# A change to a kernel

A Trainium2 kernel in Tile for eight cores. Each change is traced through the code before it is run; then its result is given, and at the end why.

## The inputs

From the reference program:

~~~python
D_MODEL = 1024
BATCH = 1
SEQ = 256
DEPTH = 2
N_MIXERS = 2
DIFF_HEAD_DIM = 64
DIFF_HEADS = D_MODEL // (2 * DIFF_HEAD_DIM)
MOBA_HEAD_DIM = 64
MOBA_HEADS = D_MODEL // MOBA_HEAD_DIM
MOBA_BLOCK = 256
MOBA_TOPK = 3
Q_BLOCK = 128
MOBA_Q_CHUNK = 16
D_FF = 2816
N_EXPERTS = 8
TOP_K_EXPERTS = 2
D_EXPERT = 3584
NORM_EPS = 1e-6
SUBLN_EPS = 1e-5
N_DIFF_LAYERS = (DEPTH + 1) // 2
N_MOBA_LAYERS = DEPTH // 2
kernel_name = 'hybrid_diffattn_moba_moe_trunk'
_drawn_inputs = setup_float32
def setup_float32(seed: int = 0) -> dict:
    key = jax.random.key(0)
    ks = jax.random.split(key, 18)
    D = D_MODEL
    nrm = jax.random.normal
    return {
        'x': nrm(ks[0], (BATCH, SEQ, D), jnp.float32),
        'norm_mix': 1.0 + 0.02 * nrm(ks[1], (DEPTH, D), jnp.float32),
        'norm_ffn': 1.0 + 0.02 * nrm(ks[2], (DEPTH, D), jnp.float32),
        'diff_w_qkv': nrm(ks[3], (N_DIFF_LAYERS, D, 3 * D), jnp.float32) * D ** -0.5,
        'diff_w_o': nrm(ks[4], (N_DIFF_LAYERS, D, D), jnp.float32) * D ** -0.5,
        'diff_lambda': 0.1 * nrm(ks[5], (N_DIFF_LAYERS, 4, DIFF_HEAD_DIM), jnp.float32),
        'diff_subln': 1.0 + 0.02 * nrm(ks[6], (N_DIFF_LAYERS, 2 * DIFF_HEAD_DIM), jnp.float32),
        'moba_w_qkv': nrm(ks[7], (N_MOBA_LAYERS, D, 3 * D), jnp.float32) * D ** -0.5,
        'moba_w_o': nrm(ks[8], (N_MOBA_LAYERS, D, D), jnp.float32) * D ** -0.5,
        'ffn_w_gate': nrm(ks[9], (N_DIFF_LAYERS, D, D_FF), jnp.float32) * D ** -0.5,
        'ffn_w_up': nrm(ks[10], (N_DIFF_LAYERS, D, D_FF), jnp.float32) * D ** -0.5,
        'ffn_w_down': nrm(ks[11], (N_DIFF_LAYERS, D_FF, D), jnp.float32) * D_FF ** -0.5,
        'moe_router': nrm(ks[12], (N_MOBA_LAYERS, D, N_EXPERTS), jnp.float32) * D ** -0.5,
        'moe_w_gate': nrm(ks[13], (N_MOBA_LAYERS, N_EXPERTS, D, D_EXPERT), jnp.float32) * D ** -0.5,
        'moe_w_up': nrm(ks[14], (N_MOBA_LAYERS, N_EXPERTS, D, D_EXPERT), jnp.float32) * D ** -0.5,
        'moe_w_down': nrm(ks[15], (N_MOBA_LAYERS, N_EXPERTS, D_EXPERT, D), jnp.float32) * D_EXPERT ** -0.5,
        'final_norm': 1.0 + 0.02 * nrm(ks[16], (D,), jnp.float32),
    }
def setup_float32(seed=0):
    import zlib
    import numpy as np
    out = dict(_drawn_inputs(seed))
    spreads = {}
    factors = {}
    for name, (base, spread) in spreads.items():
        noise = np.random.default_rng([zlib.crc32(name.encode()), seed]).standard_normal(out[name].shape)
        drawn = base * np.exp(spread * noise) if base else spread * noise
        out[name] = __import__('jax').numpy.asarray(drawn.astype(out[name].dtype))
    for name, factor in factors.items():
        out[name] = (out[name] * factor).astype(out[name].dtype)
    return out
def setup_inputs():
    return {k: jnp.asarray(v).astype(jnp.bfloat16) for k, v in setup_float32(0).items()}
~~~

## The kernel

This version passes the check below.

~~~python
import math
import numpy as np
import concourse.bass as bass
from concourse import mybir
BF = mybir.dt.bfloat16
F16 = mybir.dt.float16
F32 = mybir.dt.float32
I32 = mybir.dt.int32
U32 = mybir.dt.uint32
OP = mybir.AluOpType
AF = mybir.ActivationFunctionType
AX = mybir.AxisListType
GROUPS = [list(range(8))]
ALL = ("core_a", "core_b", "hbm")
NEG = -1.0e30
LAM_INIT = 0.8 - 0.6 * math.exp(0.0)
def input_shard_spec():
    return {
        "diff_w_o": (None, ALL, None),
        "moba_w_o": (None, ALL, None),
        "ffn_w_gate": (None, None, ALL),
        "ffn_w_up": (None, None, ALL),
        "ffn_w_down": (None, ALL, None),
        "moe_w_gate": (None, None, None, "hbm"),
        "moe_w_up": (None, None, None, "hbm"),
        "moe_w_down": (None, None, "hbm", None),
    }
def _alibi_table():
    t = np.zeros((8, 2, 3, 256), np.float16)
    pos = np.arange(256, dtype=np.float64)
    s8 = 2.0 ** (-8.0 * np.arange(1, 9) / 8)
    s16 = 2.0 ** (-8.0 * np.arange(1, 17) / 16)
    for c in range(8):
        for j, s in enumerate((s8[c], s16[2 * c], s16[2 * c + 1])):
            v = s * pos
            hi = v.astype(np.float16)
            t[c, 0, j] = hi
            t[c, 1, j] = (v - hi.astype(np.float64)).astype(np.float16)
    return t.reshape(8, 2, 768)
def kernel(tc, ins, outs):
    nc = tc.nc
    V, S, T, G = nc.vector, nc.scalar, nc.tensor, nc.gpsimd
    pid = nc.sync.partition_id()
    alibi = nc.inline_tensor(_alibi_table(), name="alibi_rows")
    own = np.stack([np.arange(8) // 2, 7 - np.arange(8) // 2], 1).astype(np.float32)
    pidt = nc.inline_tensor(np.repeat(own[:, None, :], 128, axis=1), name="own_experts")
    def after(dma, inst):
        tc.add_manual_dep(
            dma.ins,
            inst.ins.name,
            mybir.DependencyInfo(mybir.DependencyClass.Sync, mybir.DependencyReason.DATA),
            reason="load order",
        )
    def load(out, in_, gate=None):
        d = nc.sync.dma_start(out=out, in_=in_)
        if gate is not None:
            after(d, gate)
        return d
    with tc.sbuf_pool(name="main", bufs=1) as P:
        wg = P.tile([128, 2, 8, 1792], BF, name="wg")
        wu = P.tile([128, 2, 8, 1792], BF, name="wu")
        wd0 = P.tile([128, 14, 1024], BF, name="wd0")
        with tc.sbuf_pool(name="ov", bufs=1) as OV, tc.sbuf_pool(name="hp", bufs=1) as H, tc.sbuf_pool(name="ep", bufs=1) as E, tc.sbuf_pool(name="small", bufs=1) as Q:
            x = OV.tile([128, 2, 1024], BF, name="x", offset=0)
            u0 = OV.tile([128, 8, 256], F16, name="u0", offset=4096)
            wq0 = OV.tile([128, 8, 384], BF, name="wq0", offset=8192)
            wfg = OV.tile([128, 8, 352], F16, name="wfg", offset=14336)
            wfu = OV.tile([128, 8, 352], F16, name="wfu", offset=14336 + 5632)
            wo0 = OV.tile([128, 1024], BF, name="wo0", offset=25600)
            wfd = H.tile([128, 3, 1024], BF, name="wfd", offset=0)
            wq1 = H.tile([128, 8, 384], F16, name="wq1", offset=6144)
            wo1 = H.tile([128, 1024], BF, name="wo1", offset=12288)
            _body(nc, tc, ins, outs, V, S, T, G, pid, alibi, pidt, after, load, P, OV, H, E, Q, locals())
def _body(nc, tc, ins, outs, V, S, T, G, pid, alibi, pidt, after, load, P, OV, H, E, Q, L):
    wg, wu, wd0 = L["wg"], L["wu"], L["wd0"]
    x, u0, wq0, wfg, wfu, wo0 = L["x"], L["u0"], L["wq0"], L["wfg"], L["wfu"], L["wo0"]
    wfd, wq1, wo1 = L["wfd"], L["wq1"], L["wo1"]
    def C(shape, dt, name):
        return P.tile(shape, dt, name=name)
    zb = C([128, 256], BF, "zb")
    V.memset(zb[:], 0.0)
    onesb = C([128, 128], BF, "onesb")
    V.memset(onesb[:], 1.0)
    kb = C([128, 3, 256], F16, "kb")
    G.memset(kb[:], 0.0)
    eps5 = C([128, 1], F32, "eps5")
    eps6 = C([128, 1], F32, "eps6")
    V.memset(eps5[:], 1e-5)
    V.memset(eps6[:], 1e-6)
    load(x[:, 0, :], ins["x"][0][0:128, :])
    S.dma_start(out=x[:, 1, :], in_=ins["x"][0][128:256, :])
    grow = E.tile([32, 128], BF, name="grow", offset=8192)
    S.dma_start(out=grow[0:16, :], in_=ins["norm_mix"].rearrange("j (k p) -> (j k) p", p=128))
    S.dma_start(out=grow[16:32, :], in_=ins["norm_ffn"].rearrange("j (k p) -> (j k) p", p=128))
    lamr = E.tile([128, 256], BF, name="lamr", offset=2048)
    S.dma_start(out=lamr[:], in_=ins["diff_lambda"].rearrange("a b c -> (a b c)").partition_broadcast(128))
    subl = C([128, 1], BF, "subl")
    S.dma_start(out=subl[:], in_=ins["diff_subln"].rearrange("a p -> p a"))
    dsl = bass.ds(pid * 128, 128)
    def qkv_load(dst, w, which):
        for j in which:
            load(
                dst[:, :, j * 128 : (j + 1) * 128],
                w[:, bass.ds(pid * 128 + j * 1024, 128)].rearrange("(k p) f -> p k f", p=128),
            )
    qkv_load(wq0[:], ins["diff_w_qkv"][0], (0,))
    load(kb[0:2, :, :].rearrange("p a b -> p (a b)"), alibi[bass.ds(pid, 1), :, :].rearrange("a p f -> (a p) f"))
    qkv_load(wq0[:], ins["diff_w_qkv"][0], (1, 2))
    load(wo0[:], ins["diff_w_o"][0])
    pidc = C([128, 2], F32, "pidc")
    load(pidc[:], pidt[bass.ds(pid, 1), :, :].rearrange("a p f -> (a p) f"))
    xr = OV.tile([128, 2, 128], BF, name="xr", offset=28160)
    load(wfg[:].bitcast(BF), ins["ffn_w_gate"][0].rearrange("(k p) f -> p k f", p=128))
    load(wfu[:].bitcast(BF), ins["ffn_w_up"][0].rearrange("(k p) f -> p k f", p=128))
    load(wfd[:, 0:2, :], ins["ffn_w_down"][0][0:256].rearrange("(k p) f -> p k f", p=128))
    load(wfd[0:96, 2, :], ins["ffn_w_down"][0][256:352])
    wr = C([128, 8, 8], F16, "wr")
    wrr = E.tile([8, 1024], BF, name="wrr", offset=8192)
    load(wrr[:], ins["moe_router"][0].rearrange("(k p) e -> k (p e)", p=128))
    gfb = C([128, 128], BF, "gfb")
    for n in range(2):
        load(gfb[:, 64 * n : 64 * n + 64], ins["final_norm"][bass.ds(pid * 64 + 512 * n, 64)].partition_broadcast(128))
    e0 = nc.sync.snap(pid // 2)
    ex = (bass.ds(e0, 1), bass.ds(nc.sync.snap(7 - e0), 1))
    WG = [ins["moe_w_gate"][0, e].rearrange("a (k p) f -> p (a k) f", p=128) for e in ex]
    WU = [ins["moe_w_up"][0, e].rearrange("a (k p) f -> p (a k) f", p=128) for e in ex]
    WD = [ins["moe_w_down"][0, e].rearrange("a (k p) f -> p (a k) f", p=128) for e in ex]
    queue = []
    def enqueue(o, i):
        queue.append((o, i))
    def more(n, gate):
        for _ in range(min(n, len(queue))):
            o, i = queue.pop(0)
            load(o, i, gate)
    for j in range(3):
        src = ins["moba_w_qkv"][0][:, bass.ds(pid * 128 + j * 1024, 128)].rearrange("(k p) f -> p k f", p=128)
        for h in range(2):
            k = slice(4 * h, 4 * h + 4)
            enqueue(wq1[:, k, j * 128 : (j + 1) * 128].bitcast(BF), src[:, k, :])
    enqueue(wo1[:], ins["moba_w_o"][0])
    for e in range(2):
        for c in range(7):
            c = slice(c * 256, (c + 1) * 256)
            for sb, dr in ((wg, WG), (wu, WU)):
                for k in (slice(0, 4), slice(4, 8)):
                    enqueue(sb[:, e, k, c], dr[e][:, k, c])
    ebase = C([128, 2], F32, "ebase")
    V.memset(ebase[:], math.e)
    m05 = C([128, 2], F32, "m05")
    V.memset(m05[:], -0.5)
    idb = C([128, 128], BF, "idb")
    id16 = C([128, 128], F16, "id16")
    idf = C([128, 128], F32, "idf")
    for id_ in (idb, id16, idf):
        G.affine_select(id_[:], onesb[:], pattern=[[1, 128]], compare_op=OP.is_equal, fill=0.0, base=0, channel_multiplier=-1)
    mneg = C([128, 128], BF, "mneg")
    G.memset(mneg[:], 0.0)
    G.affine_select(mneg[:], mneg[:], pattern=[[-1, 128]], compare_op=OP.is_ge, fill=NEG, base=0, channel_multiplier=1)
    e16 = C([128, 128], F16, "e16")
    G.memset(e16[:], 0.0)
    G.memset(e16[0:2, :], 1.0)
    G.tensor_copy(xr[:], x[:, :, bass.ds(G.snap(G.partition_id() * 128), 128)])
    qT = C([128, 256], F16, "qT")
    vz = E.tile([128, 2, 2, 128], F16, name="vz", offset=11264)
    iot = C([128, 256], F16, "iot")
    ut = C([128, 128], BF, "ut")
    m1024 = C([128, 128], BF, "m1024")
    meanb = C([128, 1], BF, "meanb")
    gate = C([128, 1], F32, "gate")
    V.memset(vz[:], 0.0)
    V.memset(meanb[:], 1.0 / 1024.0)
    def late_constants():
        G.iota(iot[:], pattern=[[1, 256]], base=-1024, channel_multiplier=0, allow_small_or_imprecise_dtypes=True)
        G.affine_select(ut[:], onesb[:], pattern=[[1, 128]], compare_op=OP.is_gt, fill=0.0, base=0, channel_multiplier=-1)
        G.tensor_scalar(out=m1024[:], in0=idf[:], scalar1=-1024.0, scalar2=None, op0=OP.mult)
    def rcols(ms, eps, name):
        r = Q.tile([128, 2], F32, name=name)
        if eps is not None:
            t = Q.tile([128, 2], F32, name=name + "t")
            G.tensor_scalar(out=t[:], in0=ms, scalar1=eps, scalar2=None, op0=OP.add)
            ms = t[:]
        G.tensor_tensor(out=r[:], in0=ms, in1=m05[:], op=OP.pow)
        return r
    seen = C([1, 48], F16, "seen")
    probes = iter(range(48))
    class Section:
        def __init__(self, dsts):
            self.block = tc.collective(replica_groups=GROUPS, shared_outs=dsts, sems=len(dsts))
            self.cc = self.block.__enter__()
            self.sems = iter(self.cc.sems)
        def send(self, src, dst, probe, **kw):
            for p_ in probe:
                i_ = next(probes)
                G.tensor_copy(seen[:, i_ : i_ + 1], p_)
            r = next(self.sems)
            inc = self.cc.remote_dma_broadcast_einops(dst, src, remote_sem=r, **kw)
            return G.memset(gate[:], 0.0), (r, inc, dst)
        def gather(self, src, dst):
            sent, ticket = self.send(src, dst, [src[0:1, 0:1]], repeat="R p f -> S p R f")
            self.arrive(ticket)
            return sent
        def arrive(self, ticket):
            r, inc, dst = ticket
            self.cc.wait_inc(r, inc, acquire=[dst])
        def close(self):
            self.block.__exit__(None, None, None)
    def ebuf(name, off, pool=OV):
        return pool.tile([128, 8, 256], F16, name=name, offset=off)
    with tc.psum_pool(name="ps", bufs=7) as PS, tc.manual_schedule(engines={mybir.EngineType.PE, mybir.EngineType.Pool, mybir.EngineType.DVE, mybir.EngineType.Activation}):
        def bank(shape=(128, 512), dt=F32):
            return PS.tile(list(shape), dt, name="bank", tag="bank", bufs=7)
        wps = PS.tile([128, 512], F32, name="wps", tag="wps", bufs=1)
        def warm(n):
            for _ in range(n):
                T.matmul(wps[:, 0:256], lhsT=zb[:, 0:128], rhs=zb[:, 0:256], start=True, stop=True)
        def rdiag(rc):
            dg = E.tile([128, 2, 128], F16, name="dg", offset=10240)
            for t in range(2):
                V.tensor_scalar(out=dg[:, t, :], in0=id16[:], scalar1=rc[:, t : t + 1], scalar2=None, op0=OP.mult)
            return dg
        def rrow(dg):
            pr = bank()
            for t in range(2):
                T.matmul(pr[:, t * 128 : (t + 1) * 128], lhsT=onesb[:], rhs=dg[:, t, :], start=True, stop=True)
            rb = Q.tile([128, 256], F32, name="rb", tag="rb")
            S.copy(rb[:], pr[:, 0:256])
            return rb[:]
        def squares(hall, off):
            sq = OV.tile([128, 8, 256], BF, name="sq", offset=off)
            V.tensor_tensor(out=sq[:, 0:3, :], in0=hall[:, 0:3, :], in1=hall[:, 0:3, :], op=OP.mult)
            S.activation(sq[:, 5:8, :], hall[:, 5:8, :], AF.Square)
            V.tensor_tensor(out=sq[:, 3:5, :], in0=hall[:, 3:5, :], in1=hall[:, 3:5, :], op=OP.mult)
            return sq
        def means(sq, pr=None):
            pr = bank() if pr is None else pr
            for t in range(2):
                for k in range(8):
                    T.matmul(
                        pr[:, t : t + 1], lhsT=sq[:, k, t * 128 : (t + 1) * 128], rhs=meanb[:, 0:1],
                        start=(k == 0), stop=(k == 7),
                    )
            ms = Q.tile([128, 2], F32, name="ms", tag="ms", bufs=2)
            V.tensor_scalar(out=ms[:], in0=pr[:, 0:2], scalar1=1e-6, scalar2=None, op0=OP.add)
            return ms
        warm(8)
        ss0 = Q.tile([128, 2], F32, name="ss0")
        tab = Q.tile([128, 1], F32, name="tab")
        S.activation(tab[:], zb[:, 0:1], AF.Exp)
        pt = [bank([128, 2, 256], BF) for _ in range(4)]
        for t in range(2):
            junk = E.tile([128, 1024], BF, name="junk", offset=4096 + 2048 * t)
            S.activation(junk[:], x[:, t, :], AF.Square, scale=1.0 / 32.0, accum_out=ss0[:, t : t + 1])
            for k in range(8):
                T.transpose(pt[k // 2][:, k % 2, t * 128 : (t + 1) * 128], x[:, t, k * 128 : (k + 1) * 128], idb[:])
            if t == 0:
                pg = bank([128, 32], BF)
                T.transpose(pg[:, 0:32], grow[:], idb[0:32, 0:32])
                gT = C([128, 32], F32, "gT")
                V.tensor_copy(gT[:], pg[:, 0:32])
                warm(3)
        warm(6)
        for k in range(8):
            if k in (3, 5, 7):
                S.activation(u0[:, k, :], pt[k // 2][:, k % 2, :], AF.Copy, scale=gT[:, k : k + 1])
            else:
                V.tensor_scalar(out=u0[:, k, :], in0=pt[k // 2][:, k % 2, :], scalar1=gT[:, k : k + 1], scalar2=None, op0=OP.mult)
        rc0 = rcols(ss0[:], 1e-6, "rc0")
        dg0 = rdiag(rc0)
        lp = E.tile([128, 2, 64], F32, name="lp", offset=0)
        l4 = lamr[:].rearrange("p (a b c) -> p a b c", a=2, b=2)
        V.tensor_tensor(out=lp[:], in0=l4[:, :, 0, :], in1=l4[:, :, 1, :], op=OP.mult)
        ls = Q.tile([128, 2], F32, name="ls")
        V.tensor_reduce(out=ls[:], in_=lp[:], axis=AX.X, op=OP.add)
        le = Q.tile([128, 2], F32, name="le")
        S.activation(le[:], ls[:], AF.Exp)
        nlam = C([128, 1], F32, "nlam")
        V.tensor_tensor(out=nlam[:], in0=le[:, 1:2], in1=le[:, 0:1], op=OP.subtract)
        V.tensor_scalar(out=nlam[:], in0=nlam[:], scalar1=-LAM_INIT, scalar2=None, op0=OP.add)
        subs = C([128, 1], F32, "subs")
        V.tensor_scalar(out=subs[:], in0=subl[:], scalar1=1.0 - LAM_INIT, scalar2=None, op0=OP.mult)
        def fold(dst, src, gcol, act=False):
            for k in range(8):
                g = gT[:, gcol + k : gcol + k + 1]
                if act:
                    S.activation(dst[:, k, :], src[:, k, :], AF.Copy, scale=g)
                else:
                    V.tensor_scalar(out=dst[:, k, :], in0=src[:, k, :], scalar1=g, scalar2=None, op0=OP.mult)
        def project(hall, w, j, out):
            for k in range(8):
                T.matmul(out, lhsT=w[:, k, j * 128 : (j + 1) * 128], rhs=hall[:, k, :], start=(k == 0), stop=(k == 7))
        def parts(off):
            return OV.tile([128, 8, 2, 128], F16, name="fs", offset=off)
        def scaled(fs, pd, rc, order):
            for b in order:
                t, h = b // 2, b % 2
                d, src = fs[:, 4 * h : 4 * h + 4, t, :], pd[b][:].rearrange("p (n c) -> p n c", n=4)
                if b % 2:
                    S.activation(d, src, AF.Copy, scale=rc[t] if rc else 1.0)
                else:
                    V.tensor_scalar(out=d, in0=src, scalar1=rc[t] if rc else 1.0, scalar2=None, op0=OP.mult)
        def spread(sec, fs, fr, order):
            sent, ticket = sec.send(
                fs[:].rearrange("p s t c -> p s (t c)"), fr[:].rearrange("p r t c -> p r (t c)"),
                [fs[0:1, 4 * (b % 2), b // 2, 0:1] for b in order], rearrange="R p S f -> S p R f",
            )
            sec.arrive(ticket)
            return sent
        def frbuf(off):
            return OV.tile([128, 8, 2, 128], F16, name="fr", offset=off)
        def flat(fr):
            return fr[:].rearrange("p r t c -> p r (t c)")
        def reduced(fr, res=None):
            ph = bank()
            for t in range(2):
                c = slice(t * 128, (t + 1) * 128)
                if res is not None:
                    T.matmul(ph[:, c], lhsT=res[:, t, :], rhs=idb[:], start=True, stop=False)
                for r in range(8):
                    T.matmul(ph[:, c], lhsT=fr[:, r, t, :], rhs=id16[:], start=(r == 0 and res is None), stop=(r == 7))
            return ph
        STAGES = ((1, 0), (1, 1), (0, 0), (0, 1))
        def biases(pair, kbi):
            sc = {}
            for qt, i in STAGES:
                nk = 128 * (qt + 1)
                sc[qt, i] = bank()
                T.matmul(sc[qt, i][:, 0:nk], lhsT=e16[:], rhs=kb[:, kbi + (i if pair else 0), 0:nk], start=True, stop=False)
                T.matmul(sc[qt, i][:, nk - 128 : nk], lhsT=idb[:], rhs=mneg[:], start=False, stop=False)
            return sc
        def attention(hall, w, wo, sq, sc, pair, kbi, pace, nxt):
            pqk, pr, pv = bank(), bank(), bank()
            rb = Q.tile([128, 256], F32, name="rb", tag="rb")
            project(hall, w, 0, pqk[:, 0:256])
            if pair:
                for t in range(2):
                    for k in (0, 1, 2, 5, 6, 7, 3, 4):
                        T.matmul(pr[:, 256 + t : 257 + t], lhsT=sq[:, k, t * 128 : (t + 1) * 128], rhs=meanb[:, 0:1], start=(k == 0), stop=(k == 4))
                rc = Q.tile([128, 2], F32, name="rc2")
                S.activation(rc[:], pr[:, 256:258], AF.Sqrt, bias=eps6[:])
                V.reciprocal(out=rc[:], in_=rc[:])
                dg = rdiag(rc)
            else:
                rc, dg = rc0, dg0
            if pair:
                project(hall, w, 1, pqk[:, 256:512])
            for t in range(2):
                T.matmul(pr[:, t * 128 : (t + 1) * 128], lhsT=onesb[:], rhs=dg[:, t, :], start=True, stop=True)
            S.copy(rb[:], pr[:, 0:256])
            if not pair:
                project(hall, w, 1, pqk[:, 256:512])
            if not pair:
                sc = biases(False, kbi)
            def values(t):
                for k in range(8):
                    T.matmul(pv[:, t * 128 : (t + 1) * 128], lhsT=hall[:, k, t * 128 : (t + 1) * 128], rhs=w[:, k, 256:384], start=(k == 0), stop=(k == 7))
            def store_values(t):
                if pair:
                    S.copy(
                        vz[:, t].rearrange("p i (h c) -> p (i h) c", c=64)[:, 0:4:3, :],
                        pv[:, t * 128 : (t + 1) * 128].rearrange("p (i c) -> p i c", c=64),
                    )
                else:
                    S.copy(v[:, t, :], pv[:, t * 128 : (t + 1) * 128])
            values(0)
            kT = E.tile([128, 256], F16, name="kT", offset=4096)
            v = E.tile([128, 2, 128], F16, name="v", offset=4608)
            V.scalar_tensor_tensor(out=qT[:], in0=pqk[:, 0:256], scalar=0.125, in1=rb[:], op0=OP.mult, op1=OP.mult)
            i = V.tensor_tensor(out=kT[:], in0=pqk[:, 256:512], in1=rb[:], op=OP.mult)
            more(pace[0], i)
            store_values(0)
            if pair:
                S.activation(tab[:], zb[:, 0:1], AF.Exp)
            for qt, i in STAGES:
                nk = 128 * (qt + 1)
                r = slice(64 * i, 64 * i + 64)
                T.matmul(sc[qt, i][:, 0:nk], lhsT=qT[r, qt * 128 : (qt + 1) * 128], rhs=kT[r, 0:nk], start=False, stop=True)
            values(1)
            warm(9)
            aT = E.tile([128, 2, 2, 256], F16, name="aT", offset=0)
            p = [E.tile([128, 2, 256], F16, name="p", offset=2048 + 1024 * qt) for qt in range(2)]
            dr = [E.tile([128, 2, 128], F16, name="dr", offset=5120 + 512 * qt) for qt in range(2)]
            nm = Q.tile([128, 4], F32, name="nm", tag="nm", bufs=1)
            sm = Q.tile([128, 4], F32, name="sm", tag="sm", bufs=1)
            rs = Q.tile([128, 4], F32, name="rs", tag="rs", bufs=1)
            for qt, i in STAGES:
                nk = 128 * (qt + 1)
                j = slice(2 * qt + i, 2 * qt + i + 1)
                d = V.tensor_reduce(out=nm[:, j], in_=sc[qt, i][:, 0:nk], axis=AX.X, op=OP.max, negate=True)
                S.activation(p[qt][:, i, 0:nk], sc[qt, i][:, 0:nk], AF.Exp, bias=nm[:, j], accum_out=sm[:, j])
                if i:
                    more(pace[2 - qt], d)
            store_values(1)
            if not pair:
                S.activation(tab[:], zb[:, 0:1], AF.Sqrt)
            def weights(qt, i):
                j = slice(2 * qt + i, 2 * qt + i + 1)
                V.reciprocal(out=rs[:, j], in_=sm[:, j])
                V.tensor_scalar(
                    out=dr[qt][:, i, :], in0=id16[:], scalar1=rs[:, j],
                    scalar2=nlam[:] if (i == 1 and not pair) else 1.0, op0=OP.mult, op1=OP.mult,
                )
            ni = 2 if pair else 1
            def turned(qt, kt):
                pt = bank([128, 2, 128])
                for i in range(2):
                    T.matmul(
                        pt[:, i if pair else 0, :], lhsT=p[qt][:, i, kt * 128 : (kt + 1) * 128], rhs=dr[qt][:, i, :],
                        start=(pair or i == 0), stop=(pair or i == 1),
                    )
                return pt
            def store(pt, qt, kt, act=False):
                d, src = aT[:, kt, 0:ni, qt * 128 : (qt + 1) * 128], pt[:, 0:ni, :]
                if act:
                    return S.activation(d, src, AF.Copy, scale=rc[:, kt : kt + 1])
                return V.tensor_scalar(out=d, in0=src, scalar1=rc[:, kt : kt + 1], scalar2=None, op0=OP.mult)
            weights(1, 0)
            weights(1, 1)
            pt = [turned(1, 0), turned(1, 1)]
            weights(0, 0)
            weights(0, 1)
            store(pt[0], 1, 0)
            d = store(pt[1], 1, 1, act=pair)
            more(pace[3], d)
            warm(2)
            pt = turned(0, 0)
            store(pt, 0, 0)
            oT = Q.tile([128, 256], F16, name="oT", tag="snd", bufs=2)
            so = Q.tile([128, 2], F32, name="so", tag="so", bufs=1)
            ro = Q.tile([128, 2], F32, name="ro", tag="ro", bufs=1)
            fs = parts(8192)
            pd = {}
            def output(qt):
                c = slice(qt * 128, (qt + 1) * 128)
                po = bank()
                if pair:
                    for kt in range(qt + 1):
                        for i in range(2):
                            T.matmul(po[:, 0:128], lhsT=vz[:, kt, i, :], rhs=aT[:, kt, i, c], start=(kt + i == 0), stop=(kt == qt and i == 1))
                    if qt:
                        V.tensor_copy(oT[:, c], po[:, 0:128])
                    else:
                        S.copy(oT[:, c], po[:, 0:128])
                else:
                    for kt in range(qt + 1):
                        T.matmul(po[:, 0:128], lhsT=aT[:, kt, 0, c], rhs=v[:, kt, :], start=(kt == 0), stop=(kt == qt))
                    jk = Q.tile([128, 128], BF, name="jk", tag="jk", bufs=2)
                    S.activation(jk[:], po[:, 0:128], AF.Square, scale=128.0**-0.5, accum_out=so[:, qt : qt + 1])
                    S.activation(ro[:, qt : qt + 1], so[:, qt : qt + 1], AF.Sqrt, bias=eps5[:])
                    po2 = bank()
                    for kt in range(qt + 1):
                        T.matmul(po2[:, 0:128], lhsT=v[:, kt, :], rhs=aT[:, kt, 0, c], start=(kt == 0), stop=(kt == qt))
                    V.tensor_scalar(out=oT[:, c], in0=po2[:, 0:128], scalar1=subs[:], scalar2=None, op0=OP.mult)
                    V.reciprocal(out=ro[:, qt : qt + 1], in_=ro[:, qt : qt + 1])
            def product(qt):
                for h in range(2):
                    pd[2 * qt + h] = bank()
                    T.matmul(pd[2 * qt + h][:], lhsT=oT[:, qt * 128 : (qt + 1) * 128], rhs=wo[:, h * 512 : (h + 1) * 512], start=True, stop=True)
                scaled(fs, pd, None if pair else [ro[:, 0:1], ro[:, 1:2]], (2 * qt, 2 * qt + 1))
            warm(3)
            output(1)
            output(0)
            warm(2)
            product(1)
            product(0)
            fr, hall = frbuf(0), ebuf(*nxt)
            sec = Section([flat(fr), hall[:]])
            sent = spread(sec, fs, fr, (2, 3, 0, 1))
            return fr, sec, hall, sent
        fr, sec, hall, sent = attention(u0, wq0, wo0, None, None, False, 0, (1, 1, 1, 1), ("h1all", 4096))
        more(3, sent)
        late_constants()
        blk = T.snap(T.partition_id() // 2)
        fold(wfg, wfg[:].bitcast(BF), 16)
        fold(wfu, wfu[:].bitcast(BF), 16, act=True)
        warm(18)
        ph = reduced(fr, xr)
        h1s = Q.tile([128, 256], F16, name="h1s", tag="snd", bufs=2)
        V.tensor_copy(h1s[:], ph[:, 0:256])
        h1T = E.tile([128, 256], F32, name="h1T", offset=6144)
        h1c = S.copy(h1T[:], ph[:, 0:256])
        sent = sec.gather(h1s[:], hall[:])
        sec.close()
        after(S.activation(tab[:], zb[:, 0:1], AF.Silu), h1c)
        more(6, sent)
        warm(18)
        sq = squares(hall, 8192)
        aF = OV.tile([128, 3, 256], F16, name="aF", offset=12288)
        gu = []
        for f in range(3):
            m = 128 if f < 2 else 96
            c = slice(f * 128, f * 128 + m)
            gu.append(bank([128, 2, 256]))
            for j, w in enumerate((wfg, wfu)):
                for k in range(8):
                    mm = T.matmul(gu[f][0:m, j, :], lhsT=w[:, k, c], rhs=hall[:, k, :], start=(k == 0), stop=(k == 7))
                if f == 0 and j == 0:
                    ms = means(sq)
                    rc1 = rcols(ms[:], None, "rc1")
                    dg = rdiag(rc1)
                if f == 1 and j == 0:
                    rb1 = rrow(dg)
            more(3, mm)
        z, th = [], []
        for f in range(4):
            if f < 3:
                m = 128 if f < 2 else 96
                z.append(E.tile([128, 256], F32, name="z", offset=1024 * f))
                th.append(E.tile([128, 256], F32, name="th", offset=3072 + 1024 * f))
                V.tensor_tensor(out=z[f][0:m, :], in0=gu[f][0:m, 0, :], in1=rb1[0:m, :], op=OP.mult)
                S.activation(th[f][0:m, :], z[f][0:m, :], AF.Silu)
            if f > 0:
                g = f - 1
                m = 128 if g < 2 else 96
                V.tensor_tensor(out=aF[0:m, g, :], in0=th[g][0:m, :], in1=gu[g][0:m, 1, :], op=OP.mult)
        fs, pd = parts(0), [bank() for _ in range(4)]
        for f in range(3):
            m = 128 if f < 2 else 96
            for b in range(4):
                t, h = b // 2, b % 2
                T.matmul(pd[b][:], lhsT=aF[0:m, f, t * 128 : (t + 1) * 128], rhs=wfd[0:m, f, h * 512 : (h + 1) * 512], start=(f == 0), stop=(f == 2))
        scaled(fs, pd, [rc1[:, 0:1], rc1[:, 1:2]], range(4))
        fr, hall = frbuf(8192), ebuf("h2all", 4096)
        sec = Section([flat(fr), hall[:]])
        sent = spread(sec, fs, fr, range(4))
        S.activation(tab[:], zb[:, 0:1], AF.Sqrt)
        more(3, sent)
        fold(wq1, wq1[:].bitcast(BF), 8)
        pw = bank([128, 8, 8], BF)
        for e in range(8):
            T.transpose(pw[:, e, :], wrr[:].rearrange("k (p e) -> k e p", e=8)[:, e, :], idb[0:8, 0:8])
        fold(wr, pw[:].rearrange("p e k -> p k e"), 24, act=True)
        warm(22)
        ph = reduced(fr)
        h2s = Q.tile([128, 256], F16, name="h2s", tag="snd", bufs=2)
        ev = V.tensor_tensor(out=h2s[:], in0=ph[:, 0:256], in1=h1T[:], op=OP.add)
        sent = sec.gather(h2s[:], hall[:])
        sec.close()
        more(7, sent)
        h2T = E.tile([128, 256], F32, name="h2T", offset=8192)
        V.tensor_tensor(out=h2T[:], in0=ph[:, 0:256], in1=h1T[:], op=OP.add)
        sc = biases(True, 1)
        warm(17)
        sq = squares(hall, 8192)
        fr, sec, h3all, sent = attention(hall, wq1, wo1, sq, sc, True, 1, (2, 2, 2, 1), ("h3all", 14336))
        more(3, sent)
        S.activation(tab[:], zb[:, 0:1], AF.Silu)
        warm(18)
        ph = reduced(fr)
        h3s = Q.tile([128, 256], F16, name="h3s", tag="snd", bufs=2)
        V.tensor_tensor(out=h3s[:], in0=ph[:, 0:256], in1=h2T[:], op=OP.add)
        sent = sec.gather(h3s[:], h3all[:])
        sec.close()
        more(99, sent)
        gu = [bank([128, 2, 256]) for _ in range(4)]
        for t_ in gu:
            V.memset(t_[:], 0.0)
        off = V.snap((V.partition_id() % 2) * 64)
        warm(21)
        sq = OV.tile([128, 8, 256], BF, name="sq", offset=22528)
        S.activation(sq[:, 5:7, :], h3all[:, 5:7, :], AF.Square)
        V.tensor_tensor(out=sq[:, 0:4, :], in0=h3all[:, 0:4, :], in1=h3all[:, 0:4, :], op=OP.mult)
        V.tensor_tensor(out=sq[:, 7:8, :], in0=h3all[:, 7:8, :], in1=h3all[:, 7:8, :], op=OP.mult)
        G.tensor_tensor(out=sq[:, 4:5, :], in0=h3all[:, 4:5, :], in1=h3all[:, 4:5, :], op=OP.mult)
        pl = wps[:, 256:272].rearrange("p (t e) -> p t e", t=2)
        for t in range(2):
            for k in range(8):
                T.matmul(pl[:, t, :], lhsT=h3all[:, k, t * 128 : (t + 1) * 128], rhs=wr[:, k, :], start=(k == 0), stop=(k == 7))
        m8 = Q.tile([128, 2, 8], F32, name="m8")
        i8 = Q.tile([128, 2, 8], U32, name="i8")
        lg = Q.tile([128, 2, 8], F32, name="lg")
        V.tensor_copy(lg[:], pl)
        for t in range(2):
            V.max(out=m8[:, t, :], in_=lg[:, t, :])
        for t in range(2):
            V.max_index(out=i8[:, t, :], in_max=m8[:, t, :], in_values=lg[:, t, :])
        eq = Q.tile([128, 2, 2, 2], F32, name="eq")
        for e in range(2):
            V.tensor_scalar(out=eq[:, :, e, :], in0=i8[:, :, 0:2], scalar1=pidc[:, e : e + 1], scalar2=None, op0=OP.is_equal)
        selb = Q.tile([128, 2, 2], BF, name="selb")
        V.tensor_tensor(out=selb[:], in0=eq[:, :, :, 0], in1=eq[:, :, :, 1], op=OP.add)
        ptok = [[bank([128, 8, 128], F16)], [bank([128, 4, 128], F16), bank([128, 4, 128], F16)]]
        utok = OV.tile([128, 2, 8, 128], F16, name="utok", offset=8192)
        def tokens(t):
            n = len(ptok[t])
            for k in range(8):
                T.transpose(ptok[t][k * n // 8][:, k % (8 // n), :], h3all[:, k, t * 128 : (t + 1) * 128], id16[:])
            S.copy(utok[:, t, 0 : 8 // n, :], ptok[t][0][:])
        tokens(0)
        ms = means(sq, wps[:, 272:274])
        rc3 = rcols(ms[:], None, "rc3")
        tokens(1)
        pp = wps[:, 276:282].rearrange("p (j e) -> p j e", j=3)
        T.matmul(pp[:, 2, :], lhsT=onesb[:], rhs=selb[:, 0, :], start=True, stop=False)
        T.matmul(pp[:, 2, :], lhsT=onesb[:], rhs=selb[:, 1, :], start=False, stop=True)
        T.matmul(pp[:, 0, :], lhsT=ut[:], rhs=selb[:, 0, :], start=True, stop=False)
        T.matmul(pp[:, 0, :], lhsT=m1024[:], rhs=selb[:, 0, :], start=False, stop=True)
        T.matmul(pp[:, 1, :], lhsT=onesb[:], rhs=selb[:, 0, :], start=True, stop=False)
        T.matmul(pp[:, 1, :], lhsT=ut[:], rhs=selb[:, 1, :], start=False, stop=False)
        T.matmul(pp[:, 1, :], lhsT=m1024[:], rhs=selb[:, 1, :], start=False, stop=True)
        pos = Q.tile([128, 3, 2], F32, name="pos")
        cnt = Q.tile([128, 8], I32, name="cnt")
        V.tensor_scalar(out=cnt[:, 0:2], in0=pp[:, 2, :], scalar1=1.0, scalar2=256.0, op0=OP.max, op1=OP.min)
        V.tensor_scalar(out=cnt[:, 2:3], in0=pp[:, 2, 0:1], scalar1=4.0, scalar2=35.0, op0=OP.max, op1=OP.min)
        V.tensor_scalar(out=cnt[:, 3:4], in0=pp[:, 2, 1:2], scalar1=58.0, scalar2=98.0, op0=OP.max, op1=OP.min)
        V.tensor_copy(utok[:, 1, 4:8, :], ptok[1][1][:])
        V.tensor_copy(pos[:], pp)
        def widths(eng, et, lo, hi, base, fills=()):
            _, vals = nc.values_load_multi_w_load_instructions(
                cnt[0:1, lo:hi], engines=[et], min_val=1, max_val=256,
                skip_runtime_bounds_check_because="the instruction that writes the counts clamps them to 1 to 256",
            )
            vals = list(vals)
            for i, fn in enumerate(fills):
                vals[i - len(fills)] = fn(vals[i - len(fills)])
            regs = [eng.shape_register(base + i) for i in range(hi - lo)]
            eng.move_shape(regs, [[(1, v)] for v in vals])
            return regs
        Pm = OV.tile([128, 2, 2, 256], BF, name="Pm", offset=12288)
        xT = [E.tile([128, 8, 256], BF, name="xT", offset=4096 * e) for e in range(2)]
        dl = Q.tile([128, 2], F32, name="dl")
        ed = Q.tile([128, 2], F32, name="ed")
        def select(e):
            for t in range(2):
                V.tensor_scalar(out=Pm[:, e, t, :], in0=iot[:], scalar1=pos[:, t, e : e + 1], scalar2=rc3[:, t : t + 1], op0=OP.is_equal, op1=OP.mult)
        def tokens_of(e, b):
            px = gu[3] if e == 0 and b == 3 else bank([128, 2, 256])
            for k in (2 * b, 2 * b + 1):
                pk = px[:, k % 2, :]
                for t in range(2):
                    T.matmul(pk.shape_from_register(shp[e]), lhsT=utok[:, t, k, :], rhs=Pm[:, e, t, :].shape_from_register(shp[e]), start=(t == 0), stop=(t == 1))
            for k in (2 * b, 2 * b + 1):
                pk = px[:, k % 2, :]
                if b % 2:
                    S.activation(xT[e][:, k, :].shape_from_register(sshp[e]), pk.shape_from_register(sshp[e]), AF.Copy, scale=gT[:, 24 + k : 25 + k])
                else:
                    V.tensor_scalar(out=xT[e][:, k, :].shape_from_register(vshp[e]), in0=pk.shape_from_register(vshp[e]), scalar1=gT[:, 24 + k : 25 + k], scalar2=None, op0=OP.mult)
        select(0)
        PEN, DVE, ACT = mybir.EngineType.PE, mybir.EngineType.DVE, mybir.EngineType.Activation
        for _ in range(6):
            T.matmul(gu[0][:, 0, :], lhsT=zb[:, 0:128], rhs=zb[:], start=True, stop=True)
        *shp, fsh, gsh = widths(T, PEN, 0, 4, 0, fills=[lambda v: T.snap(v * (-8) + 288), lambda v: T.snap(v * (-6) + 600)])
        vshp = widths(V, DVE, 0, 2, 0)
        sshp = widths(S, ACT, 0, 2, 0)
        for b in range(4):
            tokens_of(0, b)
        V.tensor_tensor(out=dl[:], in0=m8[:, :, 1], in1=m8[:, :, 0], op=OP.subtract)
        V.tensor_tensor(out=dl[:], in0=dl[:], in1=rc3[:], op=OP.mult)
        G.tensor_tensor(out=ed[:], in0=ebase[:], in1=dl[:], op=OP.pow)
        select(1)
        gt = Q.tile([128, 2, 2], F32, name="gt")
        Pg = wg[:, 0, 0, 0:1024].rearrange("p (t e s) -> p t e s", t=2, e=2)
        h3k = C([128, 2, 2, 64], F16, "h3k")
        def gates():
            w1 = Q.tile([128, 2], F32, name="w1")
            V.tensor_scalar(out=w1[:], in0=ed[:], scalar1=1.0, scalar2=None, op0=OP.add)
            V.reciprocal(out=w1[:], in_=w1[:])
            for t in range(2):
                V.scalar_tensor_tensor(out=gt[:, t, :], in0=eq[:, t, :, 1], scalar=ed[:, t : t + 1], in1=eq[:, t, :, 0], op0=OP.mult, op1=OP.add)
                V.tensor_scalar(out=gt[:, t, :], in0=gt[:, t, :], scalar1=w1[:, t : t + 1], scalar2=None, op0=OP.mult)
        def second_widths():
            c2 = Q.tile([128, 2], F32, name="c2")
            V.tensor_scalar(out=c2[:], in0=pos[:, 2, :], scalar1=128.5, scalar2=None, op0=OP.is_gt)
            for j in range(2):
                V.tensor_scalar(out=cnt[:, 4 + 2 * j : 6 + 2 * j], in0=c2[:], scalar1=128.0 * (1 + j), scalar2=1.0, op0=OP.mult, op1=OP.max)
        def scatter(e):
            for t in range(2):
                V.tensor_scalar(out=Pg[:, t, e, :], in0=iot[:], scalar1=pos[:, t, e : e + 1], scalar2=gt[:, t, e : e + 1], op0=OP.is_equal, op1=OP.mult)
        def residual():
            pr = bank([128, 2, 2, 128], F16)
            for n in range(2):
                for t in range(2):
                    T.transpose(pr[:, n, t, :], h3all[:, bass.ds(blk + 4 * n, 1), t * 128 : (t + 1) * 128].rearrange("p a b -> p (a b)"), id16[:])
            V.tensor_copy(h3k[:], pr[:, :, :, bass.ds(off, 64)])
        hT = [H.tile([128, 14, 256], BF, name="hT", offset=7168 * e) for e in range(2)]
        turn = [0]
        def gbank(n):
            turn[0] += 1
            return gu[turn[0] % n]
        def filler(to, w=None):
            w = w or fsh
            T.matmul(to.shape_from_register(w), lhsT=zb[:, 0:128], rhs=zb[:].shape_from_register(w), start=True, stop=True)
        def expert_up(e):
            for f in range(14):
                if e == 0 and f > 6:
                    filler(wps[:, 0:256])
                b = gbank(4)
                c = slice(f * 128, (f + 1) * 128)
                for j, w in enumerate((wg, wu)):
                    for k in range(8):
                        T.matmul(b[:, j, :].shape_from_register(shp[e]), lhsT=w[:, e, k, c], rhs=xT[e][:, k, :].shape_from_register(shp[e]), start=(k == 0), stop=(k == 7))
                s = E.tile([128, 256], F32, name="gs", offset=8192 + 1024 * (f % 2))
                S.activation(s[:], b[:, 0, :], AF.Silu)
                V.tensor_tensor(out=hT[e][:, f, :], in0=b[:, 1, :], in1=s[:], op=OP.mult)
                yield f
        due = []
        def later(n, fn):
            due.append((n, fn))
            due.sort(key=lambda d: d[0])
        def run(n):
            while due and due[0][0] <= n:
                due.pop(0)[1]()
        def experts_down():
            wds = (wd0, wd1)
            def turned(j, e, n, s):
                st, y = yst[s % 4], yt[j % 2]
                c = slice((n % 2) * 128, (n % 2) * 128 + 128)
                T.matmul(y[:, 0, c], lhsT=st[:, 0:128], rhs=idb[:], start=True, stop=True)
                T.matmul(y[:, 1, c].shape_from_register(shp2[0][e]), lhsT=st[:, 128:256], rhs=idb[:].shape_from_register(shp2[0][e]), start=True, stop=True)
                if n % 2:
                    c = slice((n // 2) * 256, (n // 2) * 256 + 256)
                    V.tensor_copy(ysb[e][:, 0, c], y[:, 0, :])
                    S.activation(ysb[e][:, 1, c].shape_from_register(s2[e]), y[:, 1, :].shape_from_register(s2[e]), AF.Copy)
            def group(y, e, n, lo, hi):
                for f in range(lo, hi):
                    T.matmul(
                        y.shape_from_register(shp[e]), lhsT=wds[e][:, f, n * 128 : (n + 1) * 128],
                        rhs=hT[e][:, f, :].shape_from_register(shp[e]), start=(f == 0), stop=(f == 13),
                    )
            def evacuate(y, e, n, s):
                if n % 2:
                    V.tensor_scalar(out=yst[s % 4][:].shape_from_register(vshp[e]), in0=y.shape_from_register(vshp[e]), scalar1=1.0, scalar2=None, op0=OP.mult)
                else:
                    S.activation(yst[s % 4][:].shape_from_register(sshp[e]), y.shape_from_register(sshp[e]), AF.Copy)
            ring = [gu[0][:, 0, :], gu[1][:, 0, :], gu[0][:, 1, :], gu[1][:, 1, :]]
            later(5, lambda: begin(0))
            later(7, lambda: begin(1))
            order = [(1, 0), (1, 1), (1, 2), (0, 0), (1, 3), (0, 1), (0, 2), (0, 3)]
            cuts = {(0, 2): (0, 7, 14), (0, 3): (0, 7, 11, 14)}
            for j, (e, q) in enumerate(order):
                ys = [ring[s % 4] for s in (2 * j, 2 * j + 1)]
                w = gsh if e else fsh
                if (e, q) not in cuts:
                    for i in range(2):
                        s = 2 * j + i
                        if e:
                            filler(ys[i], w)
                        group(ys[i], e, 2 * q + i, 0, 14)
                        evacuate(ys[i], e, 2 * q + i, s)
                        run(s)
                        later(s + 2, lambda j=j, e=e, n=2 * q + i, s=s: turned(j, e, n, s))
                else:
                    s = 2 * j
                    edge = cuts[e, q]
                    filler(ys[0], w)
                    for lo, hi in zip(edge, edge[1:]):
                        for i in range(2):
                            group(ys[i], e, 2 * q + i, lo, hi)
                        if hi < 14 and s < 15:
                            run(s)
                            s += 1
                    for i in range(2):
                        evacuate(ys[i], e, 2 * q + i, 2 * j + i)
                    if q == 2:
                        run(2 * j + 1)
                        for i in range(2):
                            later(2 * j + 2, lambda j=j, n=2 * q + i, s=2 * j + i: turned(j, 0, n, s))
                if e == 0 and q < 2:
                    later(2 * j + 5 - q, lambda q=q: combine(q))
                    if q == 0:
                        later(2 * j + 6, lambda: begin(2))
            begin(3)
            for i in range(2):
                turned(7, 0, 6 + i, 14 + i)
            combine(2)
            combine(3)
            finish_half(0, orc[0], spare[0:2])
            S.activation(tab[:], zb[:, 0:1], AF.Sqrt)
        for f in expert_up(0):
            if 1 <= f <= 4:
                tokens_of(1, f - 1)
            if f == 5:
                residual()
                wd1 = OV.tile([128, 14, 1024], BF, name="wd1", offset=0)
                for q in range(4):
                    c = slice(q * 256, (q + 1) * 256)
                    for i, j in ((0, 7), (7, 14)):
                        enqueue(wd1[:, i:j, c], WD[1][:, i:j, c])
                for q in range(4):
                    c = slice(q * 256, (q + 1) * 256)
                    for i, j in ((0, 14),) if q < 2 else ((0, 7), (7, 14)) if q == 2 else ((0, 7), (7, 11), (11, 14)):
                        enqueue(wd0[:, i:j, c], WD[0][:, i:j, c])
                more(99, None)
                second_widths()
            if f == 12:
                r4 = widths(T, PEN, 4, 8, 4)
                shp2 = (r4[0:2], r4[2:4])
                s2 = widths(S, ACT, 6, 8, 2)
        PgT = Q.tile([128, 2, 2, 256], BF, name="PgT")
        for f in expert_up(1):
            if f == 0:
                gates()
            if f in (1, 2):
                scatter(f - 1)
            if f in (4, 5):
                ee = f - 4
                pt = bank([128, 2, 256], BF)
                for cc in range(2):
                    for t in range(2):
                        T.transpose(pt[:, cc, t * 128 : (t + 1) * 128], Pg[:, t, ee, cc * 128 : (cc + 1) * 128], idb[:])
                V.tensor_copy(PgT[:, ee, :, :], pt[:])
        yst = [E.tile([128, 256], BF, name="yst", offset=10240 + 512 * i) for i in range(4)]
        for y_ in yst:
            V.memset(y_[:], 0.0)
        yt = [PS.tile([128, 2, 256], F32, name="yt", tag="wps", bufs=1), gu[3]]
        ysb = [E.tile([128, 2, 1024], BF, name="ysb", offset=4096 * e) for e in range(2)]
        snd = [E.tile([128, 8, 2, 64], F16, name="snd_o", offset=8192), H.tile([128, 8, 2, 64], F16, name="snd_o", offset=7168)]
        orc = [H.tile([128, 8, 128], F16, name="orc", offset=9216 + 2048 * n) for n in range(2)]
        po = {}
        spare = [bank([128, 256]) for _ in range(3)] + [gu[2][:].rearrange("p a b -> p (a b)")[:, 0:256]]
        def add(q, e, t):
            c, tok = slice(q * 256, (q + 1) * 256), slice(t * 128, (t + 1) * 128)
            T.matmul(po[q, t][:], lhsT=PgT[:, e, 0, tok], rhs=ysb[e][:, 0, c], start=(e == 1), stop=False)
            T.matmul(
                po[q, t][:].shape_from_register(shp2[1][e]), lhsT=PgT[:, e, 1, tok],
                rhs=ysb[e][:, 1, c].shape_from_register(shp2[1][e]), start=False, stop=(e == 0),
            )
        def begin(q):
            for t in range(2):
                po[q, t] = spare[2 * (q % 2) + t]
                add(q, 1, t)
        def combine(q):
            n = q // 2
            for t in range(2):
                add(q, 0, t)
                d = snd[n][:, (q % 2) * 4 : (q % 2) * 4 + 4, t, :]
                src = po[q, t][:].rearrange("p (s f) -> p s f", f=64)
                if t == 0:
                    V.tensor_copy(d, src)
                else:
                    S.copy(d, src)
            if q % 2:
                done[n] = tail.send(snd[n][:].rearrange("p s t f -> p s (t f)"), orc[n][:], [snd[n][0:1, 4 * (q % 2), t, 0:1] for t in range(2)], rearrange="R p S f -> S p R f")
        fin = [C([128, 66], F32, "fin"), C([128, 66], F32, "fin")]
        fall = wg[:, 0, 1:3, 0:1056].bitcast(F32).rearrange("p n (r w) -> p n r w", w=66)
        def finish_half(n, orc, banks):
            tail.arrive(done[n][1])
            fv = fin[n][:, 0:64].bitcast(F16)
            for t in range(2):
                po = banks[t][:, 0:64]
                T.matmul(po, lhsT=id16[:], rhs=h3k[:, n, t, :], start=True, stop=False)
                for r in range(8):
                    T.matmul(po, lhsT=id16[:], rhs=orc[:, r, t * 64 : t * 64 + 64], start=False, stop=(r == 7))
                jk = Q.tile([128, 128], BF, name="jk", tag="jk", bufs=2)
                S.activation(jk[:, 0:64], po, AF.Square, accum_out=fin[n][:, 64 + t : 65 + t])
                V.tensor_tensor(out=fv[:, t * 64 : t * 64 + 64], in0=po, in1=gfb[:, 64 * n : 64 * n + 64], op=OP.mult)
            done[2 + n] = tail.send(fin[n][:], fall[:, n], [fv[0:1, 64 * t : 64 * t + 1] for t in range(2)], repeat="R p f -> S p R f")
        done = {}
        tail = Section([orc[0][:], orc[1][:], fall[:, 0], fall[:, 1]])
        experts_down()
        for _ in range(8):
            T.matmul(spare[0][:], lhsT=zb[:, 0:128], rhs=zb[:], start=True, stop=True)
        finish_half(1, orc[1], [g_[:, 0, :] for g_ in gu[0:2]])
        for n in range(2):
            tail.arrive(done[2 + n][1])
        tail.close()
        sf = Q.tile([128, 2], F32, name="sf")
        V.tensor_reduce(out=sf[:], in_=fall[:, :, :, 64:66].rearrange("p n r t -> p t n r"), axis=AX.XY, op=OP.add)
        rcf = Q.tile([128, 2], F32, name="rcf")
        S.activation(rcf[:], sf[:], AF.Sqrt, scale=1.0 / 1024.0, bias=eps6[:])
        V.reciprocal(out=rcf[:], in_=rcf[:])
        ob = H.tile([128, 2, 2, 8, 64], BF, name="ob", offset=0)
        fo = fall[:, :, :, 0:64].bitcast(F16).rearrange("p n r (t f) -> p t n r f", t=2)
        for t, n in ((0, 0), (1, 0), (0, 1), (1, 1)):
            if (t, n) == (1, 0):
                S.activation(ob[:, t, n, :, :], fo[:, t, n, :, :], AF.Copy, scale=rcf[:, t : t + 1])
            else:
                V.tensor_scalar(out=ob[:, t, n, :, :], in0=fo[:, t, n, :, :], scalar1=rcf[:, t : t + 1], scalar2=None, op0=OP.mult)
            q_ = nc.sync if t == 0 else nc.scalar
            q_.dma_start(out=outs[0][0, 128 * t : 128 * t + 128, 512 * n : 512 * n + 512], in_=ob[:, t, n].rearrange("p r f -> p (r f)"))
~~~

## The check

Each version is built for the chip and then run in the instruction-level simulator with its race detector on. The run must end, and the outputs must be finite and agree with the reference within bounds. A version can fail by a data race, a semaphore race, a deadlock, NaN or inf, wrong values, a read of memory that it has not written, or a refusal by the build. The simulator fills memory that was never written with NaN and refuses most reads of bytes that still belong to an earlier tile. Tile gives a tile its slot at its first write; tiles of one tag take their slots in the order in which the code first writes them, while other ready work may be reordered; a deadlock over slots is found when the kernel is built.

## Change 1, to the kernel above

~~~diff
--- before.py
+++ after.py
@@ -722,13 +722,13 @@
                 else:
                     S.activation(yst[s % 4][:].shape_from_register(sshp[e]), y.shape_from_register(sshp[e]), AF.Copy)
             ring = [gu[0][:, 0, :], gu[1][:, 0, :], gu[0][:, 1, :], gu[1][:, 1, :]]
-            later(5, lambda: begin(0))
-            later(7, lambda: begin(1))
             order = [(1, 0), (1, 1), (1, 2), (0, 0), (1, 3), (0, 1), (0, 2), (0, 3)]
             cuts = {(0, 2): (0, 7, 14), (0, 3): (0, 7, 11, 14)}
             for j, (e, q) in enumerate(order):
                 ys = [ring[s % 4] for s in (2 * j, 2 * j + 1)]
                 w = gsh if e else fsh
+                if j == 2:
+                    later(5, lambda: (begin(0), begin(1)))
                 if (e, q) not in cuts:
                     for i in range(2):
                         s = 2 * j + i
@@ -760,7 +760,16 @@
                         later(2 * j + 6, lambda: begin(2))
             begin(3)
             for i in range(2):
-                turned(7, 0, 6 + i, 14 + i)
+                n = 6 + i
+                st, y = yst[(14 + i) % 4], yt[1 - i]
+                c = slice(i * 128, i * 128 + 128)
+                T.matmul(y[:, 0, c], lhsT=st[:, 0:128], rhs=idb[:], start=True, stop=True)
+                T.matmul(y[:, 1, c].shape_from_register(shp2[0][0]), lhsT=st[:, 128:256], rhs=idb[:].shape_from_register(shp2[0][0]), start=True, stop=True)
+            S.copy(ysb[0][:, 0, 768:896], yt[1][:, 0, 0:128])
+            V.tensor_copy(ysb[0][:, 0, 896:1024], yt[0][:, 0, 128:256])
+            for i in range(2):
+                c, d = slice(768 + 128 * i, 896 + 128 * i), slice(128 * i, 128 * i + 128)
+                S.activation(ysb[0][:, 1, c].shape_from_register(sh[0]), yt[1 - i][:, 1, d].shape_from_register(sh[0]), AF.Copy)
             combine(2)
             combine(3)
             finish_half(0, orc[0], spare[0:2])
@@ -785,6 +794,7 @@
                 r4 = widths(T, PEN, 4, 8, 4)
                 shp2 = (r4[0:2], r4[2:4])
                 s2 = widths(S, ACT, 6, 8, 2)
+                sh = widths(S, ACT, 4, 5, 4)
         PgT = Q.tile([128, 2, 2, 256], BF, name="PgT")
         for f in expert_up(1):
             if f == 0:
~~~

### Trace

1. Hunks in order.
 - Hunk 1 deletes `later(5, lambda: begin(0))` and `later(7, lambda: begin(1))`. At `j == 2` it registers one callback at 5 that runs both, which touches `spare[0..3]`, `ysb[1]` and `PgT`.
 - Hunk 2 replaces the last two `turned` calls by inline code. It uses `yt[1]` for block 6 and `yt[0]` for block 7, `yst[2]` and `yst[3]`, and writes `ysb[0]` columns 768 to 1024 through four copies.
 - Hunk 3 adds `sh = widths(S, ACT, 4, 5, 4)`: `cnt[0:1, 4:5]` goes into ACT shape register 4.

2. Hunk 1, order of callbacks. `begin(1)` runs `add(1, 1, t)`, which reads `ysb[1][:, 0, 256:512]` and the same columns of half 1. Those come from `turned` for block n=3, which is j=1, s=3, registered by `later(s + 2, ...)` at 5. Is `begin(1)` now traced ahead of that writer?
 - At j=1, i=1, `run(3)` executes and then the s=3 callback is appended with key 5.
 - At j=2, before the inner loop, the new callback is appended with key 5.
 - `due.sort(key=lambda d: d[0])` is stable, so `turned` s=3 stays first.
 - At j=2, i=0, `run(4)` pops only `turned` s=2. At i=1, `run(5)` pops `turned` s=3, then `begin(0)`, then `begin(1)`.
 So the writes of blocks 2 and 3 are traced before the reads, and Tile sees ordinary read-after-write pairs. `begin(0)` needs columns 0:256, written by `turned` s=1 at `run(3)`. The registration at j=2 is what keeps this right; at the old place the callback would have come first.

3. Hunk 1, PSUM. `begin(1)` opens groups in `spare[2]` and `spare[3]`, the latter being the first 256 columns of `gu[2]`. Can another `start=True` clear those bits while the groups stay open until `combine(1)`?
 - `ring` uses only `gu[0]` and `gu[1]`, and `yt` is the `wps` slot plus `gu[3]`.
 - `begin(2)` takes `spare[0]` and `spare[1]`.
 - `begin(3)` takes `spare[2]` and `spare[3]`, but is called after the loop. `combine(1)` is registered at j=5 with key 2*5+5-1 = 14 and runs at `run(14)` inside j=7.
 No intruder exists. `gu[2]` was last read in `expert_up(1)`, traced earlier, so that write-after-read edge is tracked. First writes of the bank tag still go `spare[0]`, `[1]`, `[2]`: three new tiles plus four `gu` fill seven slots, and the transposition banks of `expert_up(1)` have had their last reads by then.

4. Hunk 1, deadlock. PE is manually scheduled, so `begin(1)` on PE waits for the V and ACT copies of block 3. Those sit behind the evacuations of s=4 and s=5, whose matmuls PE issued earlier. V and ACT therefore need nothing that PE holds behind `begin(1)`, and no cycle forms.

5. Hunk 2, matmuls. For i=0, `yst[14 % 4]` is `yst[2]` and y is `yt[1]`, columns 0:128. For i=1, `yst[3]` goes to `yt[0]`, columns 128:256. Evacuations with s=14 and s=15 wrote those stagings just before: n=6 on ACT, n=7 on V. Half 1 uses `shp2[0][0]`, as `turned` did for e=0.
 Does `yt[0]` still hold live data? Job 6 used it (6 % 2 = 0) for blocks 4 and 5. Both its callbacks have key 14 and run after the first cut of j=7, including the copies to `ysb[0]` columns 512:768. Those readers are traced earlier, so the new matmul waits for them. The groups in that bank are complete and read, so clearing its bits is harmless. `wps` itself has no use after the `expert_up(0)` fillers, so its shared slot is not wanted back.

6. Hunk 2, copies with numbers. `S.copy` moves `yt[1][:, 0, 0:128]` to columns 768:896. `V.tensor_copy` moves `yt[0][:, 0, 128:256]` to 896:1024. Each source range is exactly what its matmul wrote.
 In half 1, `cnt[4]` is `c2[0] * 128` with a maximum against 1, so it is 128 or 1.
 - With 128: two copies of 128 columns fill 768:1024, and `add(3, 0, t)` reads 256 columns through `shp2[1][0]`, loaded from `cnt[6]` = 256.
 - With 1: the copies write columns 768 and 896, from `yt[1][:, 1, 0]` and `yt[0][:, 1, 128]`, both written one wide by PE. `add` reads only column 768. Column 896 is spare.
 Could an unwritten column be read? In neither case: the same comparison sets all of these widths.

7. Bank conflicts. V reads `yt[0]` half 0 while the last ACT copy reads `yt[0]` half 1, in the same bank. The Trainium skill's PSUM page says two engines on one bank and quadrant collide even when both read. Both are accesses to the one tile `yt[0]`, and Tile serialises two engines' accesses to one bank within a tensor, so a semaphore separates them. `S.copy` on `yt[1]` beside PE writing `yt[0]` is two banks: `gu[3]` and the `wps` slot. ACT order (`yt[1]`, `yt[1]`, `yt[0]`) needs only earlier PE and V work.

8. Operand rules. ACT and V read fp32 PSUM and write bf16 SBUF, both allowed. `S.copy` and `AF.Copy` are filler functions present in every table set, so no wrong table is met before the later `AF.Sqrt`.

9. Hunk 3. Who writes `cnt[:, 4:5]` before the load? `second_widths()` at f == 5 writes 4:6 with j=0, and the load is at f == 12. ACT holds registers 0 and 1 (`sshp`) and 2 and 3 (`s2`), so index 4 collides with nothing; PE uses up to 7. With `fills=()` the loop is empty, and `regs` has one entry, matching `sh[0]`. The declared maximum of 256 over a 128-column operand occurs for PE too, on `y[:, 1, c]`; the loaded value never exceeds 128.
 Name check: `sh` is a local of `_body`, bound before `experts_down()` runs. The new locals `n`, `st`, `y`, `c` and `d` in `experts_down` do not shadow anything its nested functions use, since those take parameters, defaults or own locals.

10. Remaining order. `combine(2)` reads columns 512:768 from job 6, and `combine(3)` reads the new columns. Sends, probes and semaphore counts are unchanged.

11. Weighing: no fault was found. The riskiest new access is `begin(1)` reading block 3 of `ysb[1]` in the same `run(5)`. It is closed by the stable `due.sort(key=lambda d: d[0])` together with the registration at `j == 2`. Next is the reuse of `yt[0]`, closed by job 6's copies being traced before it. The forecast is a pass, with a little doubt left for the single-value load and ACT's fifth shape register.

Verdict before the run: it passes the check (chance of passing: 89 in 100).

### Result

The version passed the check.

## Why change 1 passed

A near version read memory that it had not written, or went out of bounds:

~~~text
concourse.bass_interp.WorkerFailure: Worker process crashed during simulation: 1 (exit code 1), 2 (exit code 1), 3 (exit code 1), 4 (exit code 1), 5 (exit code 1), 6 (exit code 1), 7 (exit code 1), 8 (exit code 1)
Worker 1 raised RuntimeError: Attempt to read data for sbuf tensor ysb_1881 (id: 172) accessed memory that's potentially conflicting with
- th_630 (line 508, id: 89)
- xT_1145 (line 619, id: 128)
~~~

From that version to this one:

~~~diff
--- before.py
+++ after.py
@@ -723,6 +723,4 @@
                     S.activation(yst[s % 4][:].shape_from_register(sshp[e]), y.shape_from_register(sshp[e]), AF.Copy)
             ring = [gu[0][:, 0, :], gu[1][:, 0, :], gu[0][:, 1, :], gu[1][:, 1, :]]
-            later(5, lambda: begin(0))
-            later(5, lambda: begin(1))
             order = [(1, 0), (1, 1), (1, 2), (0, 0), (1, 3), (0, 1), (0, 2), (0, 3)]
             cuts = {(0, 2): (0, 7, 14), (0, 3): (0, 7, 11, 14)}
@@ -730,4 +728,6 @@
                 ys = [ring[s % 4] for s in (2 * j, 2 * j + 1)]
                 w = gsh if e else fsh
+                if j == 2:
+                    later(5, lambda: (begin(0), begin(1)))
                 if (e, q) not in cuts:
                     for i in range(2):
~~~

The easiest place to break is `begin(1)`, moved from key 7 to key 5. Through `add(1, 1, t)` it reads columns 256:512 of `ysb[1]`. Those columns are copied only in the odd call, `turned` for n=3 (s=3), also keyed 5 by `later(s + 2, ...)`.

`due.sort(key=lambda d: d[0])` keeps equal keys in registration order. Under `if j == 2:` the new callback is registered after j=1 has appended `turned` for s=3. `run(5)` therefore traces the copies first, and Tile orders the reads behind them. This rule comes from the code.

The near version registered `begin(0)` and `begin(1)` at key 5 before the loop, so both preceded `turned` s=3. `begin(0)` was still safe, its columns having been copied at `run(3)`; `begin(1)` read unwritten bytes. The message fits: the first such read covers E bytes 4608 to 5120, inside `xT[1]` (from 4096) and `th[1]` (4096 to 5120). The message does not index the tiles, so that pair is likely. The two versions differ only in this registration.

In the kernel before the change, key 7 protected `begin(1)`.

The inlined last copies hold too. They fill columns 768:1024 of `ysb[0]`, and half 1 takes width 128 or 1 from the comparison that also gives `add` 256 or 1.

The trace in hindsight. Step 2 decided it: it put both callbacks at key 5, traced `run(4)` and `run(5)`, and noted that "at the old place the callback would have come first", which is the near version's fault. Steps 5 to 7 and 9 close the reuse of `yt[0]`, the split widths and shape register 4 with printed lines. The result settles, for the build and the simulator, the doubts left on the one-value load and ACT's fifth shape register. A chip run is not run.

To carry over. When a deferred callback is moved to a key that its producer also uses, check the registration order under the stable sort, and that the copy the callback reads is traced first; here only the odd block's call copies.
